# A change to a kernel

A Trainium2 kernel in raw Bass. Each change is traced through the code before it is run; then its result is given, and at the end why.

## The inputs

From the reference program:

~~~python
D_MODEL = 1024
BATCH = 1
SEQ = 256
DEPTH = 2
HEAD_DIM = 64
RET_HEADS = 4
RET_DK = 64
RET_DV = 128
DIL_HEADS = 4
SB_HEADS = 4
MIX_WIDTH = RET_HEADS * RET_DV + DIL_HEADS * HEAD_DIM + SB_HEADS * HEAD_DIM
IN_SIZES = (RET_HEADS * RET_DK, RET_HEADS * RET_DK, RET_HEADS * RET_DV, RET_HEADS * RET_DV,
            DIL_HEADS * HEAD_DIM, DIL_HEADS * HEAD_DIM, DIL_HEADS * HEAD_DIM,
            SB_HEADS * HEAD_DIM, SB_HEADS * HEAD_DIM, SB_HEADS * HEAD_DIM)
IN_WIDTH = sum(IN_SIZES)
D_FF = 2816
BLOCK = 128
RET_CHUNK = 128
WINDOWS = (128, 512, 2048)
DILATIONS = (1, 4, 16)
ROPE_THETA = 10000.0
ALPHA = (2.0 * DEPTH) ** 0.25
BETA = (8.0 * DEPTH) ** -0.25
LN_EPS = 1e-5
GN_EPS = 1e-6
FFN_RES = 0.5
N_MOD = 9
GRID_W = 64
CTX_LEN = 256
N_Q_HEADS = 8
N_KV_HEADS = 2
ATTN_WIDTH = N_Q_HEADS * HEAD_DIM
KV_WIDTH = N_KV_HEADS * HEAD_DIM
Q_BLOCK = 128
POOL_WINDOWS = (2, 4, 8, 16)
N_POOL_GROUPS = 4
POOL_GROUP_DIM = 128
CONV_WIDTH = D_MODEL
CONV_K = 3
def setup_inputs(seed=0):
    out = dict(first_inputs(seed))
    for name, value in second_inputs(seed + 1).items():
        if name != "x":
            out[name + "_2"] = value
    return out
def setup_inputs(seed=0):
    import zlib
    import numpy as np
    out = dict(_drawn_inputs(seed))
    spreads = {}
    factors = {'b_ada': 5.326,
     'ctx_2': 8.0,
     'c_ctx_2': 5.193,
     'b_mod_2': 8.0,
     'q_norm_g_2': 8.0,
     'k_norm_g_2': 8.0,
     'pool_scale_2': 8.0}
    for name, (base, spread) in spreads.items():
        noise = np.random.default_rng([zlib.crc32(name.encode()), seed]).standard_normal(out[name].shape)
        drawn = base * np.exp(spread * noise) if base else spread * noise
        out[name] = __import__('jax').numpy.asarray(drawn.astype(out[name].dtype))
    for name, factor in factors.items():
        out[name] = (out[name] * factor).astype(out[name].dtype)
    return out
~~~

## The kernel

This version passes the check below. Parts that the changes do not touch are left out, as marked.

~~~python
from contextlib import ExitStack
import numpy as np
import concourse.bass as bass
from concourse import mybir
F32 = mybir.dt.float32
R32 = mybir.dt.float32r
ALU = mybir.AluOpType
ACT = mybir.ActivationFunctionType
AX_X = mybir.AxisListType.X
P = 128
S = 256
TT = S // P
D = 1024
KC = D // P
FF = 2816
TILES = FF // P
STEP = 2 * P
PAIRS = (TILES - 2) // 4
LAYERS = 2
HD = 64
RDV = 128
NH = 4
IN_W = 3072
# ... lines 24 to 30 left out
RQ, RK, RV, RG, DQ, DK, DV, SQ, SK, SV = 0, 256, 512, 1024, 1536, 1792, 2048, 2304, 2560, 2816
# ... lines 32 to 36 left out
FIRST_JOBS = 2
JOBS_LAYER = 3 * PAIRS
assert FIRST_JOBS + LAYERS * JOBS_LAYER == JOBS
MIX_IN_USES = IN_W * D // (P * 2048)
# ... lines 41 to 47 left out
SLOTS = 12
# ... lines 49 to 55 left out
    def at(self, name, inst=0):
        return inst * len(self.names) + self.names.index(name) + 1
    def sig(self, name):
        assert self.names[self.next] == name, (self.names[self.next], name)
        self.next = (self.next + 1) % len(self.names)
        return self.s
# ... lines 62 to 109 left out
def build(nc, A, out):
    with ExitStack() as ctx:
# ... lines 112 to 126 left out
        W = sb("W", [P, SLOTS, 2048])
        tmp = sb("tmp", [P, TT, D])
        scr = sb("scr", [P, SCR])
# ... lines 130 to 132 left out
        uT = sb("uT", [P, KC, S])
        y_tok = tmp
# ... lines 135 to 155 left out
        stats = sb("stats", [P, 8, 6])
# ... lines 157 to 161 left out
        K = {n: sb("k_" + n, list(A[n].shape)) for n in CONSTS if n not in MIXER_ONLY}
        k_mixer = sb("k_mixer", [P, 2048])
        at = 0
# ... lines 165 to 171 left out
        psum = ctx.enter_context(nc.psum_tensor("psum", [P, 8, 512], F32))
        def part(of, at, *shape):
            n = int(np.prod(shape))
            v = of[:, at:at + n]
            names = "abcd"[:len(shape)]
            if len(shape) > 1:
                v = v.rearrange(f"p ({' '.join(names)}) -> p {' '.join(names)}", **dict(zip(names[:-1], shape)))
            return v
# ... lines 180 to 182 left out
        silu_g = part(att_0, 0, 2, S)
# ... lines 184 to 187 left out
        d_lo = part(parts, 10240, 2, D)
        u_hi = part(parts, 12288, KC, S)
        u_lo = part(parts, 14336, KC, S)
        h_hi = part(parts, 16384, 2, S)
# ... lines 192 to 197 stand in the diff
        stb_l = proj[:, :, SQ:SQ + 3 * P]
        rope_a, rope_b = gate_row[:, 0:512], gate_row[:, 512:1024]
        proj2 = carve(0, TT, MIX2_W)
# ... lines 201 to 225 left out
        conv_yT = uT
# ... lines 227 to 261 left out
        mod_taken = sem("mod_taken")
# ... lines 263 to 280 left out
        acc_t0 = sem("first_token_tile_summed")
        acc_half = sem("half_of_second_token_tile_summed")
# ... lines 283 to 288 left out
        qm_clean = sem("qm_zeroed_again")
        tr_pe = sem("turned_banks")
        tr_act = sem("uT_half_act")
# ... lines 292 to 300 stand in the diff
                      + sum([([f"T{n + 1}"] if n < 15 else []) + [f"V{n}"] + ([f"S{n + 3}"] if n < 13 else [])
                             for n in range(16)], [])
                      + ["yT0", "yT1", "out"])
        m2_act = steps("mix2_act", "c0 c1 p00 p01 p10 p11 rms p02 p12 kT q e0 e1 grp0 grp1 PT0".split()
# ... lines 305 to 307 left out
        cv_pe = steps("conv_pe", sum([[f"f{fb}a", f"f{fb}"] for fb in range(KC)], []) + ["out"])
        cv_act = steps("conv_act", [f"f{fb}" for fb in range(KC)])
        cv_dve = steps("conv_dve", [f"f{fb}" for fb in range(KC)])
# ... lines 311 to 314 left out
        r_dve = steps("router_dve", ["max", "aff", "slot", "sel"] + [f"g{k}" for k in (1, 3, 5, 7)] + ["rest"]
# ... lines 316 to 322 left out
        MIXIN_S, MIXOUT_S = (7, 0, 6, 1, 2), (3, 4, 5, 8)
# ... lines 324 to 326 left out
        before = {}
# ... lines 328 to 341 left out
        def _(sp):
            def mod_bias_row(job, first=False):
                if not first:
                    sp.wait_ge(mod_taken, job)
                sp.dma_start(mod_bias[0:97:32, :], A["mod_b"][ds(job, 1), :].rearrange("a (h n) -> (a h) n", h=4)
                             ).then_inc(bias_landed, 16)
            def mix_bias_row(job, n):
                sp.wait_ge(mod_taken, job - 1 if n else job)
# ... lines 350 to 374 left out
            def step_weights(l, k, parity, j, used, between=lambda: None):
# ... lines 376 to 378 left out
                for n in range(2):
                    src = A[names[n]][ds(l, 1), :, ds(j * STEP, STEP)]
# ... lines 381 to 384 left out
                src = A[names[2]][ds(l, 1), ds(j * STEP, STEP), :]
# ... lines 386 to 402 left out
            for l in range(LAYERS):
# ... lines 404 to 407 left out
                for u in range(MIX_USES):
# ... lines 409 to 418 left out
                    if u < MIX_IN_USES:
                        g, half = MIX_GROUPS[u // 2], u % 2
                        src = A["w_in"][ds(l, 1), 512 * half:512 * half + 512, 512 * g:512 * g + 512]
                        dst = part(W[:, s, :], 0, 4, 512)
                    else:
                        r0 = 256 * (u - MIX_IN_USES)
                        src = A["w_out"][ds(l, 1), r0:r0 + 256, :]
# ... lines 426 to 606 left out
        def _(pe):
            ident = K["ident"]
            def keep_running(bank, n):
                for _ in range(n):
                    pe.matmul(psum[:, bank, 0:256], ident[:, :], K["ones"][:, :].unsqueeze(1).to_broadcast([P, 2, P]),
                              start=True, stop=True, skip_group_check=True)
            def mod_quarter(job, done, c, bank=6, first=None):
# ... lines 614 to 617 left out
                if first is None:
                    pe.wait_ge(mod_landed[c % 2], job * 32 + 16 * (c // 2 + 1 - 2 * FIRST_JOBS))
# ... lines 620 to 628 left out
            def mod_sum(job, bank=6, acc=mod_acc):
                pe.wait_ge(mod_freed[1], job * 2 + 2)
                pe.wait_ge(mod_taken, job)
# ... lines 632 to 635 left out
            def turn(src, ready):
                for b in range(4):
                    for q in range(2):
                        for t in range(TT):
                            if b == 0 and q == 0:
                                pe.wait_ge(*ready(t))
                            c = P * (2 * b + q)
                            ins = pe.transpose(psum[:, 4 + b, S * q + P * t:S * q + P * t + P], src[:, t, c:c + P], ident[:, :])
                    ins.then_inc(tr_pe, 1)
            def turn_tile(ready, t):
                pe.wait_ge(pn_x, ready)
                for kc in range(KC):
                    c = P * (kc % 4)
                    ins = pe.transpose(psum[:, 4 + 2 * t + kc // 4, c:c + P], x_tok[:, t, P * kc:P * kc + P], ident[:, :])
                    if kc % 4 == 3:
                        ins.then_inc(tr_pe, 1)
            def turn_tiles(first, waits=None):
                for t in range(TT):
                    if waits:
                        keep_running(0 if t else 7, waits[t])
                    turn_tile(first + t, t)
                if waits:
                    keep_running(0, waits[2])
            def turned_first(inst, kc):
                if kc % 2 == 0:
                    pe.wait_ge(tr_first, 4 * UT_TURNS.index(inst) + kc // 2 + 1)
            def turned(inst):
                if inst in UT_TURNS:
                    pe.wait_ge(tr_first, 4 * UT_TURNS.index(inst) + 4)
                pe.wait_ge(tr_act, inst + 2)
                pe.wait_ge(tr_dve, inst + 2)
            def ffn(l, k):
# ... lines 668 to 681 left out
                def down(t, i=0):
                    pe.wait_ge(lo_d, f0 + i * 4 + (t + 1))
                    pe.wait_ge(dve_h, f0 + i * 4 + (t + 1))
                    for tt in range(TT):
                        for n, (h_, w) in enumerate(((h_hi, d_hi), (h_hi, d_lo), (h_lo, d_hi))):
                            for h in range(2):
                                ins = pe.matmul(psum[:, 2 * tt + h, :], h_[:, t % 2, P * tt:P * tt + P],
                                                w[:, t % 2, 512 * h:512 * h + 512], start=(t == 0 and n == 0),
                                                stop=(t == TILES - 1 and n == 2), skip_group_check=True)
                        if t == TILES - 1 and tt == 0:
                            ins.then_inc(acc_t0, 1)
# ... lines 693 to 696 left out
                with pe.Fori(0, PAIRS) as i:
                    for t in range(1, 5):
                        gate_up(t + 1, i)
                        if t == 3:
                            mod_sum(l * JOBS_LAYER + i + (FIRST_JOBS + 2 * PAIRS * k))
# ... lines 702 to 726 stand in the diff
                    pe.wait_ge(s_mixer_const, 16 * len(MIXER_ONLY))
                def slot(u):
                    s = MIX_S[u]
                    n = STEPS // 2 + 2 if s < 3 else MIX_S[:u + 1].count(s)
                    pe.wait_ge(landed[s], (l * LAYER_FILLS[s] + n) * 16)
                    return s
                def project(g, t, bank):
                    for kc in range(KC):
                        u = 2 * MIX_GROUPS.index(g) + kc // 4
                        s = slot(u) if kc % 4 == 0 else MIX_S[u]
                        ins = pe.matmul(psum[:, bank, :], uT[:, kc, P * t:P * t + P],
                                        part(W[:, s, :], 0, 4, 512)[:, kc % 4, :], start=(kc == 0), stop=(kc == KC - 1))
                    ins.then_inc(m_pe.sig(f"p{g}{t}"), 1)
                def row_sum(n):
                    mod_sum(l * JOBS_LAYER + (FIRST_JOBS + PAIRS + n), MIX_BANK[n], mix_acc[n])
                def heads_turned(g, bank):
# ... lines 743 to 747 left out
                    ins.then_inc(m_pe.sig(f"qk{g}"), 1)
                def scores(b):
# ... lines 750 to 759 left out
                    ins.then_inc(m_pe.sig(f"A{b}"), 1)
                def second(b):
                    kind, hb = ATT[b]
                    bk = psum[:, 4 + 2 * (b % 2):6 + 2 * (b % 2), :]
                    if kind == DIL:
                        pe.wait_ge(m_dve.s, m_dve.at(f"p{b}", l))
# ... lines 766 to 768 left out
                    else:
                        pe.wait_ge(m_dve.s, m_dve.at(f"lk{b}", l))
                        for hh in range(2):
                            lk = stb_z[:, hh, :]
                            pe.matmul(bk[:, hh, 0:3 * P], K["later"][:, :], lk, start=True, stop=False, skip_group_check=True)
                            ins = pe.matmul(bk[:, hh, P:S], K["ones"][:, :], lk[:, S:3 * P], start=False, stop=True,
                                            skip_group_check=True)
                    ins.then_inc(m_pe.sig(f"B{b}"), 1)
                def values(b):
                    kind, hb = ATT[b]
                    if kind == DIL:
                        pe.wait_ge(m_act.s, m_act.at(f"PT{b}", l))
                    elif kind == STB:
                        pe.wait_ge(m_dve.s, m_dve.at(f"am{b}", l))
                    else:
                        pe.wait_ge(m_dve.s, m_dve.at(f"r{b}", l))
                    for hh in range(2):
                        h, w = 2 * hb + hh, VW[kind]
# ... lines 787 to 793 stand in the diff
                        pe.matmul(o[1], pT[:, P:S], v[:, 0, :], start=True, stop=False)
                        ins = pe.matmul(o[1], pT[:, S:3 * P], v[:, 1, :], start=False, stop=True)
                    ins.then_inc(m_pe.sig(f"C{b}"), 1)
                project(3, 0, 4)
                project(3, 1, 5)
                project(4, 0, 6)
                row_sum(0)
                project(4, 1, 7)
                pe.wait_ge(m_act.s, m_act.at("ev30", l))
                project(5, 0, 4)
                row_sum(1)
                pe.wait_ge(m_act.s, m_act.at("ev40", l))
                pe.wait_ge(m_dve.s, m_dve.at("rot1", l))
                heads_turned(2, 6)
                pe.wait_ge(m_act.s, m_act.at("ev31", l))
                project(5, 1, 5)
                pe.wait_ge(m_act.s, m_act.at("ev41", l))
# ... lines 811 to 813 left out
                pe.wait_ge(m_act.s, m_act.at("ev51", l))
                heads_turned(4, 6)
                pe.wait_ge(m_dve.s, m_dve.at("qk3", l))
# ... lines 817 to 819 left out
                pe.wait_ge(m_act.s, m_act.at("qk4", l))
                pe.wait_ge(m_dve.s, m_dve.at("qk5", l))
# ... lines 822 to 824 left out
                pe.wait_ge(m_act.s, m_act.at("ev00", l))
# ... lines 826 to 829 left out
                pe.wait_ge(m_act.s, m_act.at("ev01", l))
                project(1, 1, 1)
                pe.wait_ge(mod_taken, l * JOBS_LAYER + (FIRST_JOBS + 2 * PAIRS - 2))
# ... lines 833 to 835 left out
                pe.wait_ge(m_act.s, m_act.at("ev10", l))
                project(2, 0, 0)
                pe.wait_ge(m_dve.s, m_dve.at("y0", l))
                values(2)
                pe.wait_ge(m_dve.s, m_dve.at("rot0", l))
                heads_turned(0, 4)
                heads_turned(1, 5)
                pe.wait_ge(m_act.s, m_act.at("ev11", l))
                row_sum(3)
                second(3)
                pe.wait_ge(m_act.s, m_act.at("qk0", l))
                pe.wait_ge(m_dve.s, m_dve.at("qk1", l))
                scores(4)
                pe.wait_ge(m_dve.s, m_dve.at("y1", l))
                keep_running(3, 3)
# ... lines 851 to 864 stand in the diff
                        pe.wait_ge(s_const, 16 * (len(CONSTS) - len(MIXER_ONLY)))
                        turn_tiles(1)
                        keep_running(3, 9)
                    if 4 * job + c == 7:
                        keep_running(3, 2)
                    mod_quarter(job, job, c, bank=job, first=job)
            for job in range(FIRST_JOBS):
                pe.wait_ge(mod_taken, job + 1)
                for h in range(2):
                    ins = pe.matmul(psum[:, 2, 8 * job + h:8 * job + 8:2], first_row[job][:, P * h:P * h + P], ident[:, 0:97:32],
                                    start=True, stop=True)
            ins.then_inc(pe_cols, 1)
            keep_running(3, 12)
# ... lines 878 to 889 left out
            pe.wait_ge(tr_act, 10)
            def in_slot(phase, s):
                pe.wait_ge(landed[s], slot_landed(phase, s))
                return s
            for t in range(TT):
# ... lines 895 to 899 left out
                ins.then_inc(m2_pe.sig(f"c{t}"), 1)
            turned(9)
            for t, b in ((0, 0), (0, 1), (1, 0), (1, 1), (0, 2), (1, 2)):
# ... lines 903 to 909 left out
                ins.then_inc(m2_pe.sig(f"p{t}{b}"), 1)
# ... lines 911 to 914 left out
            ins.then_inc(m2_pe.sig("kT"), 1)
# ... lines 916 to 919 left out
            ins.then_inc(m2_pe.sig("q"), 1)
            pe.wait_ge(s_const2, 16 * len(CONSTS2))
            for i in range(2):
# ... lines 923 to 926 left out
                ins.then_inc(m2_pe.sig(f"pool{i}"), 1)
            pe.wait_ge(m2_act.s, m2_act.at("q"))
            pe.wait_ge(m2_dve.s, m2_dve.at("q"))
            def qk2(n):
                h, t = n // 2, n % 2
                pe.matmul(psum[:, 4 + n % 2, :], qm[:, 2 * (h % 4) + h // 4, P * t:P * t + P], kT2[:, :],
                          start=True, stop=True).then_inc(m2_pe.sig(f"S{n}"), 1)
            def prob_turned(n):
# ... lines 935 to 937 left out
                ins.then_inc(m2_pe.sig(f"T{n}"), 1)
            qk2(0)
            qk2(1)
            for i in range(2):
# ... lines 942 to 945 left out
                ins.then_inc(m2_pe.sig(f"grp{i}"), 1)
            prob_turned(0)
            qk2(2)
            for n in range(16):
# ... lines 950 to 955 left out
                                       proj2[:, 0, 512 + kv:512 + kv + HD], proj2[:, 1, 512 + kv:512 + kv + HD])):
                    ins = pe.matmul(psum[:, t, HD * h:HD * h + HD], probT[:, n % 2, P * c:P * c + P], v,
                                    start=(c == 0), stop=(c == 3))
# ... lines 959 to 964 stand in the diff
                    for t in range(TT):
# ... lines 966 to 974 stand in the diff
                        keep_running(1, 1)
                    turn_tile(15 + 4 * layer + t, t)
                    if t:
                        keep_running(1, 3)
                        turned(10 + 2 * layer)
                    for kc in range(KC):
                        if t == 0:
                            turned_first(10 + 2 * layer, kc)
                        ins = pe.matmul(psum[:, 0, EXPERTS * t:EXPERTS * t + EXPERTS], uT[:, kc, P * t:P * t + P],
                                        part(w_router[:, layer, :], 0, KC, EXPERTS)[:, kc, :], start=(kc == 0), stop=(kc == KC - 1))
                ins.then_inc(r_pe.sig("logits"), 1)
                keep_running(1, 4)
                pe.wait_ge(r_dve.s, r_dve.at("aff", layer))
                for t in range(TT):
                    ins = pe.transpose(psum[0:EXPERTS, 5, P * t:P * t + P], routeT[:, t, EXPERTS:2 * EXPERTS], ident[:, :])
                ins.then_inc(r_pe.sig("affT"), 1)
                keep_running(1, 13)
                pe.wait_ge(r_dve.s, r_dve.at("slot", layer))
# ... lines 993 to 1005 left out
                def gate_up(e, first=False, extra=False):
                    pe.wait_ge(e_set, e + (EXPERTS * layer + 1))
                    for b in range(KC):
# ... lines 1009 to 1017 left out
                        for q in range(4):
                            ins = pe.matmul(psum[32 * q:32 * q + 32, 4, :].rearrange("p (g n) -> p g n", g=2),
                                            xe_now[:, b, :], w[:, :, q, :], start=(b == 0), stop=(b == KC - 1),
                                            skip_group_check=True)
# ... lines 1022 to 1086 left out
            for fb in range(KC):
                if fb >= 2:
                    pe.wait_ge(cv_dve.s, cv_dve.at(f"f{fb - 2}"))
                for n, p in ([(n, p) for p in range(3) for n in range(3)] if fb == 0 else
# ... lines 1091 to 1100 left out
                    o = psum[:, 4 + 2 * (fb % 2) + n // 2, S * (n % 2):S * (n % 2) + S]
                    for kc in range(KC):
                        ins = pe.matmul(o, w[:, kc, :], u[:, kc, :], start=(n != 1 and p == 0 and kc == 0),
                                        stop=(p == 2 and kc == KC - 1), skip_group_check=True)
# ... lines 1105 to 1113 stand in the diff
            copy = ACT.Identity
            def mod_row(job, row=mod_out):
# ... lines 1116 to 1127 stand in the diff
                    src = psum[:, 6, P * kc:P * kc + P]
                    ins = act.activation(uT[:, kc, P:S], src, copy, bias=u_shift[:, kc:kc + 1], scale=u_scale[:, kc:kc + 1])
                if split:
                    act.drain()
                    ins = act.activation(u_hi[:, 0:4, :], uT[:, 0:4, :], copy)
                ins.then_inc(tr_act, 1)
            def turn_first(inst, s):
                act.wait_ge(cols_ready, s + 1)
                for kc in range(KC // 2 if inst in SHARED_TURNS else KC):
                    if kc % 4 == 0:
                        act.wait_ge(tr_pe, inst * 4 + kc // 4 + 1)
                    src = psum[:, 4 + kc // 4, P * (kc % 4):P * (kc % 4) + P]
                    ins = act.activation(uT[:, kc, 0:P], src, copy, bias=u_shift[:, kc:kc + 1], scale=u_scale[:, kc:kc + 1])
# ... lines 1141 to 1175 left out
            def ffn(l, k, then=None):
# ... lines 1177 to 1184 left out
                def silu(t, i=0):
# ... lines 1186 to 1188 left out
                    act.activation(silu_g[:, t % 2, :], psum[:, 4 + t % 2, 0:S], ACT.Silu).then_inc(act_silu, 1)
# ... lines 1190 to 1204 left out
            def mixer(l):
                if l == 0:
                    act.wait_ge(s_mixer_const, 16 * len(MIXER_ONLY))
                def evacuate(g, t, bank):
                    act.wait_ge(m_pe.s, m_pe.at(f"p{g}{t}", l))
                    act.activation(proj[:, t, 512 * g:512 * g + 512], psum[:, bank, :], copy).then_inc(m_act.sig(f"ev{g}{t}"), 1)
                def row_out(n):
                    mod_row(l * JOBS_LAYER + (FIRST_JOBS + PAIRS + n))
                def heads(g, bank):
                    kind, hb = g // 2, g % 2
                    bk = psum[:, bank, :]
                    act.wait_ge(m_pe.s, m_pe.at(f"qk{g}", l))
# ... lines 1217 to 1219 left out
                    act.activation(kT[:, 2 * kind + hb, :], bk[:, S:2 * S], copy).then_inc(m_act.sig(f"qk{g}"), 1)
                def exps(b):
                    act.wait_ge(m_dve.s, m_dve.at(f"max{b}", l))
# ... lines 1223 to 1226 left out
                    ins.then_inc(m_act.sig(f"exp{b}"), 1)
                def logs(b):
                    act.wait_ge(m_dve.s, m_dve.at(f"na{b}", l))
                    act.activation(stb_l, stb_l, ACT.Exp)
                    act.drain()
                    act.activation(stb_l, stb_l, ACT.Ln, bias=K["ones"][:, 0:1]).then_inc(m_act.sig(f"ln{b}"), 1)
                def p_turned(b):
                    act.wait_ge(m_pe.s, m_pe.at(f"B{b}", l))
                    act.activation(dil_pT, psum[:, 4 + 2 * (b % 2):6 + 2 * (b % 2), 0:3 * P], copy
                                   ).then_inc(m_act.sig(f"PT{b}"), 1)
                def stick(b):
                    act.wait_ge(m_dve.s, m_dve.at(f"s{b}", l))
                    act.activation(att[b % 2], att[b % 2], ACT.Exp).then_inc(m_act.sig(f"a{b}"), 1)
# ... lines 1240 to 1252 left out
                evacuate(0, 1, 1)
                logs(1)
                p_turned(0)
                evacuate(1, 0, 0)
                exps(2)
                stick(1)
                evacuate(1, 1, 1)
                p_turned(2)
                logs(3)
                act.wait_ge(m_pe.s, m_pe.at("C2", l))
                evacuate(2, 0, 0)
# ... lines 1264 to 1275 stand in the diff
            high_gate_up(0, 0, 0)
            mod_row(1, first_row[1])
            act.wait_ge(s_const, 16 * (len(CONSTS) - len(MIXER_ONLY)))
            act.wait_ge(zeroed, 3)
            for l in range(LAYERS):
                if l == 0:
                    turn_first(0, 0)
                    turn_tiles(0, 0, split=True)
                    high_gate_up(0, 0, 1)
                else:
                    norm_turn(3, 4, split=True)
# ... lines 1287 to 1297 left out
            for b in range(4):
                if b == 2:
                    root(5, 0)
                act.wait_ge(tr_pe, 4 * 8 + b + 1)
# ... lines 1302 to 1305 left out
            ins.then_inc(tr_act, 1)
# ... lines 1307 to 1309 left out
            for t in range(TT):
                act.wait_ge(m2_pe.s, m2_pe.at(f"c{t}"))
                act.activation(ctx_kv[:, t, :], psum[:, t, 0:256], copy).then_inc(m2_act.sig(f"c{t}"), 1)
            def columns_out(t, b):
                c, w = ((0, 512), (512, 256), (768, 512))[b]
                act.wait_ge(m2_pe.s, m2_pe.at(f"p{t}{b}"))
                act.activation(proj2[:, t, c:c + w], psum[:, 3 * t + b, 0:w], copy).then_inc(m2_act.sig(f"p{t}{b}"), 1)
# ... lines 1317 to 1320 left out
            act.activation(stats[:, 0:4, :], stats[:, 0:4, :], ACT.Sqrt).then_inc(m2_act.sig("rms"), 1)
            for t in range(TT):
                columns_out(t, 2)
            act.wait_ge(m2_pe.s, m2_pe.at("kT"))
            act.activation(kT2[:, :], psum[:, 4, :], copy).then_inc(m2_act.sig("kT"), 1)
            act.wait_ge(m2_pe.s, m2_pe.at("q"))
# ... lines 1327 to 1337 left out
            for n in range(16):
                if n < 15:
                    exp2(n + 1)
                if n == 0:
                    for i in range(2):
                        act.wait_ge(m2_pe.s, m2_pe.at(f"grp{i}"))
# ... lines 1344 to 1346 left out
                act.wait_ge(m2_pe.s, m2_pe.at(f"T{n}"))
                act.activation(probT[:, n % 2, :], psum[:, 6 + n % 2, :], copy).then_inc(m2_act.sig(f"PT{n}"), 1)
            act.wait_ge(m2_pe.s, m2_pe.at("yT0"))
            act.activation(uT[:, 0:2, :], part(psum[:, 4, :], 0, 2, S), copy).then_inc(m2_act.sig("yT0"), 1)
# ... lines 1351 to 1390 left out
            def conv_rounded(fb, n):
# ... lines 1392 to 1397 left out
                if at >= 5:
                    act.wait_ge(cv_pe.s, cv_pe.at(f"f{(at - 5) // 3}a" if (at - 5) % 3 == 0 else f"f{(at - 5) // 3}"))
                act.activation(conv_hi[at % 5], conv_weight(fb, n), copy).then_inc(conv_high, 1)
# ... lines 1401 to 1403 left out
            for fb in range(KC):
# ... lines 1405 to 1407 left out
                act.wait_ge(cv_pe.s, cv_pe.at(f"f{fb}"))
                if fb >= 2:
                    act.wait_ge(cv_dve.s, cv_dve.at(f"f{fb - 2}"))
                bk = psum[:, 4 + 2 * (fb % 2), :]
                act.activation(conv_c[:, fb % 2, :], bk[:, S:2 * S], copy)
                act.activation(conv_b[:, fb % 2, :], bk[:, 0:S], copy).then_inc(cv_act.sig(f"f{fb}"), 1)
# ... lines 1414 to 1418 left out
        def _(dve):
            mul, add, sub = ALU.mult, ALU.add, ALU.subtract
            def mod_blocks(job, done, b0, b1, acc=mod_acc):
                for b in range(b0, b1):
# ... lines 1423 to 1425 left out
                    if kk == 0 or b == b0:
                        dve.wait_ge(mod_landed[c % 2], job * 32 + 16 * (c // 2 + 1 - 2 * FIRST_JOBS))
# ... lines 1428 to 1436 left out
            def mod_row(job, ready, bank=6, row=None, bias=mod_bias, odd=0):
# ... lines 1438 to 1445 left out
                dve.tensor_tensor(row[:, :], psum[:, bank, 0:256], bias[:, :], add).then_inc(mod_taken, 1)
            def columns(s, evacuated=None):
# ... lines 1448 to 1453 left out
                    dve.drain()
                    dve.tensor_tensor(u_shift[:, :], u_shift[:, :], shift_c[:, :], add).then_inc(cols_ready, 1)
                else:
# ... lines 1457 to 1468 stand in the diff
                    for kc in range(KC // 2, KC):
                        ins = dve.tensor_scalar(uT[:, kc, 0:P], psum[:, 5, P * (kc % 4):P * (kc % 4) + P],
                                                u_scale[:, kc:kc + 1], u_shift[:, kc:kc + 1], mul, add)
                        if kc % 2:
                            ins.then_inc(tr_first, 1)
                dve.wait_ge(tr_pe, inst * 4 + 4)
                for kc in range(KC // 2, KC):
                    src = psum[:, 7, P * (kc % 4):P * (kc % 4) + P]
                    ins = dve.tensor_scalar(uT[:, kc, P:S], src, u_scale[:, kc:kc + 1], u_shift[:, kc:kc + 1], mul, add)
                if split:
                    between()
                    dve.wait_ge(tr_first, 4 * UT_TURNS.index(inst) + 4)
                    dve.drain()
                    ins = dve.tensor_copy(u_hi[:, 4:8, :], uT[:, 4:8, :])
                ins.then_inc(tr_dve, 1)
                if split:
                    dve.drain()
                    for h in (1, 0):
                        if h == 0:
                            dve.wait_ge(tr_act, inst + 2)
# ... lines 1489 to 1633 left out
            def mixer(l):
# ... lines 1635 to 1664 left out
                def weighted(b):
# ... lines 1666 to 1671 left out
                    ins.then_inc(m_dve.sig(f"p{b}"), 1)
                def dil_out(b):
                    dve.wait_ge(m_pe.s, m_pe.at(f"C{b}", l))
# ... lines 1675 to 1682 left out
                    ins.then_inc(m_dve.sig(f"y{b}"), 1)
                def neg_abs(b):
                    dve.wait_ge(m_pe.s, m_pe.at(f"A{b}", l))
                    dve.tensor_scalar(stb_z, pair(b), HD ** -0.5, None, mul)
                    dve.drain()
                    dve.scalar_tensor_tensor(stb_l, stb_z, -1.0, stb_z, mul, ALU.min).then_inc(m_dve.sig(f"na{b}"), 1)
# ... lines 1689 to 1691 left out
                def keeps(b):
                    dve.wait_ge(m_act.s, m_act.at(f"ln{b}", l))
# ... lines 1694 to 1697 left out
                    mask_own(stb_z).then_inc(m_dve.sig(f"lk{b}"), 1)
                def sticks(b):
                    dve.wait_ge(m_pe.s, m_pe.at(f"B{b}", l))
                    dve.tensor_tensor(att[b % 2], att[b % 2], pair(b), add).then_inc(m_dve.sig(f"s{b}"), 1)
                def stick_mask(b):
                    dve.wait_ge(m_act.s, m_act.at(f"a{b}", l))
                    mask_own(att[b % 2]).then_inc(m_dve.sig(f"am{b}"), 1)
                def stick_out(b):
                    dve.wait_ge(m_pe.s, m_pe.at(f"C{b}", l))
                    c = P * (b // 2)
                    dve.tensor_copy(y_tok[:, :, 768 + c:768 + c + P], part(psum[:, 3, :], 0, TT, S)[:, :, c:c + P]
                                    ).then_inc(m_dve.sig(f"y{b}"), 1)
                def decayed(b):
                    dve.wait_ge(m_pe.s, m_pe.at(f"A{b}", l))
                    h = 2 * ATT[b][1]
                    dve.tensor_tensor(att[b % 2][:, :, 0:S], pair(b)[:, :, 0:S], K["decay"][:, h:h + 2, :], mul)
                    dve.tensor_tensor(att[b % 2][:, :, S:3 * P], pair(b)[:, :, S:3 * P], K["decay"][:, h:h + 2, 0:P], mul
                                      ).then_inc(m_dve.sig(f"r{b}"), 1)
# ... lines 1716 to 1745 left out
                decayed(4)
                stick_mask(3)
                decayed(5)
                stick_out(3)
# ... lines 1750 to 1756 stand in the diff
                dve.drain()
                dve.tensor_scalar(rstd[:, :], mv[:, :, 1], GN_EPS, None, add).then_inc(m_dve.sig("gn_var"), 1)
                dve.wait_ge(m_act.s, m_act.at("gn_sqrt", l))
                dve.reciprocal(rstd[:, :], rstd[:, :])
                dve.drain()
# ... lines 1762 to 1773 stand in the diff
            dve.wait_ge(cond_sig, 1)
            dve.tensor_tensor(cvec[:, 0, :, :], cvec[:, 0, :, :], cvec[:, 1, :, :], mul)
            dve.drain()
# ... lines 1777 to 1780 left out
            for job in range(FIRST_JOBS):
# ... lines 1782 to 1786 left out
            for l in range(LAYERS):
                s = 3 * l
                turn_tiles(4 * l, split=True, between=(lambda: None) if l else (lambda: low_gate_up(0, 0, 0)))
                if l == 0:
                    low_gate_up(0, 0, 1)
                    dve.wait_ge(mod_stored, 16 * FIRST_JOBS)
# ... lines 1793 to 1806 left out
                if l == LAYERS - 1:
                    dve.engine_nop().then_inc(tr_dve, 1)
# ... lines 1809 to 1847 left out
            dve.wait_ge(m2_pe.s, m2_pe.at("q"))
# ... lines 1849 to 1853 left out
            for i in range(2):
                dve.wait_ge(m2_pe.s, m2_pe.at(f"pool{i}"))
# ... lines 1856 to 1874 left out
            def experts(layer):
                X = slice(0, EXPERTS)
# ... lines 1877 to 1889 left out
                src, dst = route[X, 0, :], route[X, 1, :]
                for r in range(CAP // 8):
# ... lines 1892 to 1895 left out
                    src, dst = dst, route[X, 1 + (r + 1) % 2, :]
# ... lines 1897 to 1900 left out
                dve.tensor_tensor(route[X, 3, :], route[X, 3, :], route[X, 1, :], mul).then_inc(r_dve.sig("slot"), 1)
# ... lines 1902 to 2034 left out
~~~

## The check

Each version is built for the chip and then run in the instruction-level simulator with its race detector on. The run must end, and the outputs must be finite and agree with the reference within bounds. A version can fail by a data race, a semaphore race, a deadlock, NaN or inf, wrong values, a read of memory that it has not written, or a refusal by the build. The simulator fills memory that was never written with NaN and refuses most reads of bytes that still belong to an earlier tile. The race detector takes semaphore waits and drains, with what follows from them, as order. Queue order serves between TensorE's matmuls and transposes, except in the row-tile case below; on another engine it does not order a compute instruction's write after an earlier compute instruction's read, whatever the distance. It also counts as data races, when nothing orders them, two engines on one PSUM bank and 32-partition quadrant, reads included; two matmuls from different row tiles of one tiling mode into one bank and quadrant; and two Pool instructions in which different Q7 cores both read or both write the same 16 partitions, the cores being counted from each operand's start partition. A wait on an engine's compute instruction covers its earlier compute instructions. Most reads of SBUF or PSUM bytes last written under another tensor's name are refused, padding included.

## Change 1, to the kernel above

~~~diff
--- before.py
+++ after.py
@@ -192,6 +192,7 @@
         h_lo = part(parts, 16896, 2, S)
         proj = carve(0, TT, IN_W)
         kT = carve(6144, 6, S)
+        y_back = kT[:, 2:6, :]
         att = [part(att_0, 0, 2, 3 * P), y_tok[:, :, 0:3 * P]]
         dil_pT = proj[:, :, RG:RG + 3 * P]
         stb_z = proj[:, :, DQ:DQ + 3 * P]
@@ -292,9 +293,9 @@
         tr_dve = sem("uT_half_dve")
         s_out = sem("out_stored")
         m_pe = steps("mixer_pe", "p30 p31 p40 p41 p50 qk2 p51 qk3 p00 qk4 qk5 A0 p01 A1 B0 p10 C0 A2 B1 p11 C1 A3 B2 p20 C2 "
-                     "qk0 qk1 B3 A4 C3 A5 C4 C5 p21 out".split())
+                     "qk0 qk1 B3 A4 C3 A5 p21 C4 C5 out".split())
         m_act = steps("mixer_act", "ev30 ev31 ev40 ev41 ev50 qk2 ev51 ev00 qk4 exp0 ev01 ln1 PT0 ev10 exp2 a1 ev11 PT2 ln3 "
-                      "ev20 qk0 a3 gn_sqrt ev21 silu_g".split())
+                      "ev20 qk0 a3 ev21 silu_g gn_sqrt".split())
         m_dve = steps("mixer_dve", "rot1 qk3 qk5 max0 p0 na1 rot0 lk1 max2 s1 y0 am1 p2 y1 na3 lk3 y2 qk1 s3 r4 am3 r5 y3 "
                       "gn_var y".split())
         m2_pe = steps("mix2_pe", "c0 c1 p00 p01 p10 p11 p02 p12 kT q pool0 pool1 S0 S1 grp0 grp1 T0 S2".split()
@@ -702,25 +703,12 @@
                         down(t, i)
                 down(TILES - 1)
                 pe.wait_ge(mod_taken, l * JOBS_LAYER + (FIRST_JOBS + PAIRS + 2 * PAIRS * k))
-            def times_rows(src, slots, between=lambda: None):
-                at = []
-                for tt in range(TT):
-                    for kc in range(KC):
-                        if tt == 0 and kc % 2 == 0:
-                            at.append(slots(kc // 2))
-                        w = part(W[:, at[kc // 2], :], 0, 2, D)
-                        for h in range(2 - tt):
-                            ins = pe.matmul(psum[:, 2 * tt + h, :], src[:, kc, P * tt:P * tt + P],
-                                            w[:, kc % 2, 512 * h:512 * h + 512], start=(kc == 0), stop=(kc == KC - 1),
-                                            skip_group_check=True)
-                    if tt == 0:
-                        ins.then_inc(acc_t0, 1)
-                        between()
-                ins.then_inc(acc_half, 1)
-                for kc in range(KC):
+            def times_rows(src, at, t, blocks, order, halves=(0, 1)):
+                for kc in blocks:
                     w = part(W[:, at[kc // 2], :], 0, 2, D)
-                    ins = pe.matmul(psum[:, 3, :], src[:, kc, P:S], w[:, kc % 2, 512:D], start=(kc == 0), stop=(kc == KC - 1),
-                                    skip_group_check=True)
+                    for h in halves:
+                        ins = pe.matmul(psum[:, 2 * t + h, :], src(kc)[:, P * t:P * t + P], w[:, kc % 2, 512 * h:512 * h + 512],
+                                        start=(kc == order[0]), stop=(kc == order[-1]), skip_group_check=True)
                 return ins
             def mixer(l):
                 if l == 0:
@@ -787,7 +775,7 @@
                         pT = dil_pT[:, hh, :] if kind == DIL else att[b % 2][:, hh, :]
                         v = proj[:, :, VCOL[kind] + w * h:VCOL[kind] + w * h + w]
                         if kind == RET:
-                            o = [psum[:, t, w * h:w * h + w] for t in range(TT)]
+                            o = [psum[:, 4 + t, w * h:w * h + w] for t in range(TT)]
                         else:
                             o = [psum[:, 1 + kind, S * t + w * h:S * t + w * h + w] for t in range(TT)]
                         pe.matmul(o[0], pT[:, 0:P], v[:, 0, :], start=True, stop=True)
@@ -851,14 +839,36 @@
                 values(3)
                 scores(5)
                 pe.wait_ge(m_act.s, m_act.at("ev20", l))
-                pe.wait_ge(mod_taken, l * JOBS_LAYER + (FIRST_JOBS + 2 * PAIRS - 1))
+                project(2, 1, 0)
+                pe.wait_ge(m_dve.s, m_dve.at("r5", l))
+                pe.wait_ge(m_dve.s, m_dve.at("y3", l))
+                def y_turned(kc):
+                    for q in range(2):
+                        for t in range(TT):
+                            ins = pe.transpose(psum[:, 6 + kc // 2 % 2, S * q + P * t:S * q + P * t + P],
+                                               y_tok[:, t, P * (kc + q):P * (kc + q) + P], ident[:, :])
+                    ins.then_inc(tr_pe, 1)
+                def y_now(kc):
+                    return y_back[:, kc - 4, :] if kc >= 4 else uT[:, kc, :]
+                y_turned(4)
+                y_turned(6)
                 values(4)
                 values(5)
-                project(2, 1, 4)
-                keep_running(7, 8)
-                turn(y_tok, lambda t: (m_dve.s, m_dve.at("y", l)))
-                turned(l * 4 + 2)
-                times_rows(uT, lambda u: slot(MIX_IN_USES + u), lambda: row_sum(4)).then_inc(m_pe.sig("out"), 1)
+                order = (4, 5, 6, 7, 0, 1, 2, 3)
+                at = {u: slot(MIX_IN_USES + u) for u in range(4)}
+                pe.wait_ge(mod_taken, l * JOBS_LAYER + (FIRST_JOBS + 2 * PAIRS - 1))
+                pe.wait_ge(tr_act, l * 4 + 4)
+                times_rows(y_now, at, 0, (4, 5, 6, 7), order)
+                times_rows(y_now, at, 1, (4, 5), order)
+                pe.wait_ge(m_dve.s, m_dve.at("y", l))
+                y_turned(0)
+                y_turned(2)
+                times_rows(y_now, at, 1, (6, 7), order)
+                pe.wait_ge(tr_dve, l * 4 + 4)
+                times_rows(y_now, at, 0, (0, 1, 2, 3), order).then_inc(acc_t0, 1)
+                row_sum(4)
+                times_rows(y_now, at, 1, (0, 1, 2, 3), order, (0,)).then_inc(acc_half, 1)
+                times_rows(y_now, at, 1, (0, 1, 2, 3), order, (1,)).then_inc(m_pe.sig("out"), 1)
             for job in range(FIRST_JOBS):
                 for c in range(4):
                     if 4 * job + c == 6:
@@ -959,6 +969,9 @@
                 ins.then_inc(m2_pe.sig(f"V{n}"), 1)
                 if n < 13:
                     qk2(n + 3)
+            order = (4, 5, 6, 7, 0, 1, 2, 3)
+            at = {u: in_slot("out", MIXOUT_S[u]) for u in (2, 3)}
+            times_rows(lambda kc: uT[:, kc, :], at, 1, (4, 5, 6, 7), order)
             pe.wait_ge(m2_dve.s, m2_dve.at("y"))
             for b in range(2):
                 for q in range(2):
@@ -966,9 +979,13 @@
                         c = P * (2 * b + q)
                         ins = pe.transpose(psum[:, 4 + b, S * q + P * t:S * q + P * t + P], proj2[:, t, c:c + P], ident[:, :])
                 ins.then_inc(m2_pe.sig(f"yT{b}"), 1)
+            times_rows(lambda kc: uT[:, kc, :], at, 0, (4, 5, 6, 7), order)
             pe.wait_ge(m2_act.s, m2_act.at("yT0"))
             pe.wait_ge(m2_dve.s, m2_dve.at("yT1"))
-            times_rows(uT, lambda u: in_slot("out", MIXOUT_S[u])).then_inc(m2_pe.sig("out"), 1)
+            at.update({u: in_slot("out", MIXOUT_S[u]) for u in (0, 1)})
+            times_rows(lambda kc: uT[:, kc, :], at, 0, (0, 1, 2, 3), order).then_inc(acc_t0, 1)
+            times_rows(lambda kc: uT[:, kc, :], at, 1, (0, 1, 2, 3), order, (0,)).then_inc(acc_half, 1)
+            times_rows(lambda kc: uT[:, kc, :], at, 1, (0, 1, 2, 3), order, (1,)).then_inc(m2_pe.sig("out"), 1)
             def experts(layer):
                 for t in range(TT):
                     if t:
@@ -1105,9 +1122,14 @@
                     if (n, p) == (0, 2):
                         ins.then_inc(cv_pe.sig(f"f{fb}a"), 1)
                 ins.then_inc(cv_pe.sig(f"f{fb}"), 1)
-            keep_running(0, 6)
+            at = {u: in_slot("cout", u) for u in range(4)}
+            conv_out = lambda kc: conv_yT[:, kc, :]
+            pe.wait_ge(cv_dve.s, cv_dve.at("f5"))
+            times_rows(conv_out, at, 0, range(6), range(KC))
             pe.wait_ge(cv_dve.s, cv_dve.at("f7"))
-            times_rows(conv_yT, lambda u: in_slot("cout", u)).then_inc(cv_pe.sig("out"), 1)
+            times_rows(conv_out, at, 0, (6, 7), range(KC)).then_inc(acc_t0, 1)
+            times_rows(conv_out, at, 1, range(KC), range(KC), (0,)).then_inc(acc_half, 1)
+            times_rows(conv_out, at, 1, range(KC), range(KC), (1,)).then_inc(cv_pe.sig("out"), 1)
             experts(1)
         @block.scalar
         def _(act):
@@ -1116,12 +1138,6 @@
                 act.wait_ge(mod_taken, job + 1)
                 act.dma_start(mod_rows[ds(job, 1), :].rearrange("a (h n) -> (a h) n", h=4), row[0:97:32, :]
                               ).then_inc(mod_stored, 16)
-            def turn(inst):
-                for b in range(2):
-                    act.wait_ge(tr_pe, inst * 4 + (b + 1))
-                    for q in range(2):
-                        ins = act.activation(uT[:, 2 * b + q, :], psum[:, 4 + b, S * q:S * q + S], copy)
-                ins.then_inc(tr_act, 1)
             def turn_tiles(inst, s, split=False):
                 act.wait_ge(tr_pe, inst * 4 + 3)
                 for kc in range(KC // 2):
@@ -1264,12 +1280,14 @@
                 heads(0, 4)
                 stick(3)
                 row_out(3)
+                evacuate(2, 1, 0)
+                for b in range(2):
+                    act.wait_ge(tr_pe, (l * 4 + 2) * 4 + b + 1)
+                    ins = act.activation(y_back[:, 2 * b:2 * b + 2, :], part(psum[:, 6 + b, :], 0, 2, S), copy)
+                ins.then_inc(tr_act, 1)
+                act.activation(proj[:, :, RG:RG + 512], proj[:, :, RG:RG + 512], ACT.Silu).then_inc(m_act.sig("silu_g"), 1)
                 act.wait_ge(m_dve.s, m_dve.at("gn_var", l))
                 act.activation(rstd[:, :], rstd[:, :], ACT.Sqrt).then_inc(m_act.sig("gn_sqrt"), 1)
-                evacuate(2, 1, 4)
-                act.drain()
-                act.activation(proj[:, :, RG:RG + 512], proj[:, :, RG:RG + 512], ACT.Silu).then_inc(m_act.sig("silu_g"), 1)
-                turn(l * 4 + 2)
             act.wait_ge(s_cvec, 16)
             act.activation(cvec[:, 1, :, :], cvec[:, 0, :, :], ACT.Sigmoid).then_inc(cond_sig, 1)
             mod_row(0, first_row[0])
@@ -1457,12 +1475,6 @@
                     dve.tensor_copy(u_shift[:, :], psum[:, 2, 0:KC])
                     dve.tensor_scalar(u_scale[:, :], psum[:, 2, KC:2 * KC], 1.0, None, add).then_inc(cols_ready, 1)
                 dve.drain()
-            def turn(inst):
-                for b in (2, 3):
-                    dve.wait_ge(tr_pe, inst * 4 + (b + 1))
-                    for q in range(2):
-                        ins = dve.tensor_copy(uT[:, 2 * b + q, :], psum[:, 4 + b, S * q:S * q + S])
-                ins.then_inc(tr_dve, 1)
             def turn_tiles(inst, split=False, between=lambda: None):
                 if inst in SHARED_TURNS:
                     dve.wait_ge(tr_pe, inst * 4 + 2)
@@ -1750,7 +1762,7 @@
                 dve.wait_ge(m_pe.s, m_pe.at("C5", l))
                 for t in range(TT):
                     for h in range(NH):
-                        dve.bn_stats(stats[:, NH * t + h, :], psum[:, t, RDV * h:RDV * h + RDV])
+                        dve.bn_stats(stats[:, NH * t + h, :], psum[:, 4 + t, RDV * h:RDV * h + RDV])
                 dve.drain()
                 for n in range(2 * NH):
                     dve.bn_aggr(mv[:, n, :], stats[:, n, :])
@@ -1762,12 +1774,15 @@
                 for t in range(TT):
                     for h in range(NH):
                         n = NH * t + h
-                        dve.tensor_scalar(y_tok[:, t, RDV * h:RDV * h + RDV], psum[:, t, RDV * h:RDV * h + RDV],
+                        dve.tensor_scalar(y_tok[:, t, RDV * h:RDV * h + RDV], psum[:, 4 + t, RDV * h:RDV * h + RDV],
                                           mv[:, n, 0:1], rstd[:, n:n + 1], sub, mul)
                 dve.drain()
                 dve.wait_ge(m_act.s, m_act.at("silu_g", l))
                 dve.tensor_tensor(y_tok[:, :, 0:512], y_tok[:, :, 0:512], proj[:, :, RG:RG + 512], mul).then_inc(m_dve.sig("y"), 1)
-                turn(l * 4 + 2)
+                for b in range(2):
+                    dve.wait_ge(tr_pe, (l * 4 + 2) * 4 + b + 3)
+                    ins = dve.tensor_copy(uT[:, 2 * b:2 * b + 2, :], part(psum[:, 6 + b, :], 0, 2, S))
+                ins.then_inc(tr_dve, 1)
                 mixer_blocks(4)
             for sem_ in (hi_gu, hi_d, lo_gu, lo_d, pe_gu, pe_down, act_silu, dve_h, tr_act, tr_dve, pe_mod):
                 dve.engine_nop().then_inc(sem_, 1)
~~~

### Trace

1. The diff, hunk by hunk.
 - `y_back = kT[:, 2:6, :]`: a new view of four kT blocks.
 - Step lists: `p21` moves after `A5`, and `gn_sqrt` moves after `ev21 silu_g`.
 - PE `times_rows`: now takes blocks, order and halves; banks 2t+h.
 - `values`: RET output moves from banks 0,1 to 4,5.
 - PE mixer tail: `project(2, 1, 0)`, `y_turned` into banks 6,7, and split products.
 - PE second mixer and conv: split products, `keep_running(0, 6)` removed.
 - ACT: `turn` removed. The tail is evacuate to RG, two y_back copies, Silu, Sqrt. The `act.drain()` is gone.
 - DVE: `turn` removed, bn_stats and normalisation read banks 4,5, and two copies fill uT blocks 0..3.

2. Do the step names still follow issue order? PE issues `scores(5)`, `project(2,1,0)`, `values(4)`, `values(5)`, and the list has `A5 p21 C4 C5 out`. ACT issues ev20, qk0, a3, ev21, silu_g, gn_sqrt, as listed. DVE keeps `r5 y3 gn_var y`. The assertion in `sig` holds.

3. Turn counts at l=0: the instance is 2. `y_turned(4)`, (6), (0), (2) raise tr_pe to 9, 10, 11, 12. ACT waits for 9 and 10, DVE for 11 and 12. ACT and DVE each increment once, and PE waits for tr_act 4 and tr_dve 4, the same `inst + 2` that `turned` used. At l=1 the counts are 25..28 and 8. No increment is missing.

4. Can the turns hit a live bank? A5 lies in banks 6,7, and `r5` is waited for before `y_turned(4)` writes bank 6 (4//2 % 2 = 0) and `y_turned(6)` bank 7. The second pair reuses 6,7 after `pe.wait_ge(tr_act, l * 4 + 4)`, which is attached to ACT's last read of bank 7 and covers the read of bank 6. The sources are ready too: y_tok 512:1024 comes from y0..y3, and `y3` is waited for. Columns 0:512 are turned after `y`.

5. RET values in banks 4,5: A4 was there, and `values(4)` waits for `r4`, DVE's read of it. `values(5)` uses columns 256:512 of the same banks. DVE reads them after C5. Every group is closed before the next starts in that bank. The next visible transposes avoid 4,5, so nothing overwrites the statistics' source before `y`.

6. Bank 0: p20 is evacuated (`ev20` waited for), then p21 is written there. Could `times_rows` overwrite p21 before ACT has read it? ACT's evacuate precedes the y_back copy whose increment is tr_act 4, so the wait covers it. Bank 1: mod_taken >= l*15 + 11 (PAIRS = 5) covers row job 10, `row_sum(3)`. MIX_BANK is left out. Banks 2,3 were read by y2 and y3, which are covered.

7. Accumulation at t=0: kc 4..7, then 0..3, with start at 4 and stop at 3. At t=1: 4,5, then 6,7, then 0..3 for bank 2, then for bank 3. The start clears only its own bank, as the Trainium skill's PSUM page says of the zero region. Block kc takes weight half kc%2 of slot kc//2, the 256-row piece. acc_t0 follows both t=0 banks, and acc_half follows bank 2. Each keeps one increment. The arithmetic is complete.

8. y_back ownership: kT blocks 2..5 belong to the DIL and STB pairs (`2 * kind + hb`). Their last readers are scores up to A3, before tr_pe 9. RET uses blocks 0 and 1. ACT writes all four before PE reads. Whether a following FFN split reuses those bytes before `out` lies in lines left out, so no finding rests on it.

9. Cycles: ACT needs tr_pe 10 before tr_act. PE reaches both turns after r5 and y3, which need p21 in no way. C4 and C5 are issued before PE waits for tr_act, so DVE reaches gn_var, ACT reaches Sqrt, and DVE reaches `y`. `row_sum(4)` stands after tr_dve, and DVE then runs `mixer_blocks(4)`. This closes without a cycle. The bodies of the SP fills are left out.

10. ACT tail, neighbour by neighbour. The first write is `act.activation(proj[:, t, 512 * g:512 * g + 512], psum[:, bank, :], copy)` with g=2, t=1: proj columns 1024:1536 of token tile 1. Next come two waits on tr_pe with two copies from banks 6,7 into y_back. Then comes Silu, input and output `proj[:, :, RG:RG + 512]`, with RG = 1024. It reads and rewrites exactly the bytes of ev21. The old text had `act.drain()` directly between them, and the new text has none.

11. Does a semaphore path order it instead? ACT's later waits before Silu are for tr_pe 9 and 10. Those increments belong to PE transposes, which follow PE waits on ev20, r5 and y3. None waits for ev21: r5 needs A5, and y3 needs C3. The first PE wait that covers ev21 is tr_act 4, after the turns, and no ACT wait before Silu depends on it. So knowledge of ev21's completion does not come back to ACT. The Silu of tile 0 is different: ev20 is waited for by PE before p21, and ACT has waited for p21, so that half is ordered.

12. Could the two intervening copies serve? The Trainium skill's vector page measures one intervening DVE op removing a stale read, and says that an unsynchronised same-engine read after write is unsafe. It gives no such guarantee for ACT, whose page reports back-to-back ACTIVATEs overlapping. The check takes waits and drains as order. In-place work elsewhere, such as Exp then Ln on stb_l, has its drain. The pair is unordered by the stated rule. Some doubt remains over distance, since the check stresses distance only for a write after a read.

13. Second mixer: products 4..7 at t=1 use banks 2,3. The `yT` steps fill uT 0..3 and `grp` is issued before PT0. The lines that use grp are omitted. Banks 0,1 hold V output and are written only after `y`. Conv: `f5` covers uT blocks 0..5, `f7` the last two, and banks 0,1 are apart from 4..7. No fault is visible there.

14. Weighing: the bank moves, counts and accumulation order close. What remains is ev21's write of proj RG at t=1 against Silu's read and write of it, with the drain removed and no returning semaphore. It occurs in both layers, first at l=0. The forecast is a data race on that region. The main reservation is that the detector may accept ACT queue order across two intervening instructions.

Verdict before the run: it fails with a data race (chance of passing: 42 in 100).

### Result

The version failed with a data race.

~~~text
RaceCondition: Single-core race (core 0)
READ(scr) without proper synchronization with prior op WRITE(scr) which is Activation instruction #162, but this READ is only synchronized with Activation instructions through #160.
Prior Instruction I-6052 : ACT Activation wait:S[mixer_pe]>=32 out=[dt.float32@scr_set+4096:[[7680, 128], [1, 512]]] in=[dt.float32@psum_set:[[4096, 128], [1, 512]], 0, 1, 0] func=ActivationFunctionType.Identity  update:S[mixer_act]++1
Current Instruction I-6057 : ACT Activation out=[dt.float32@scr_set+1024:[[7680, 128], [3072, 2], [1, 512]]] in=[dt.float32@scr_set+1024:[[7680, 128], [3072, 2], [1, 512]], 0, 1, 0] func=ActivationFunctionType.Silu  update:S[mixer_act]++1
~~~

## Trying a fix

Steps 10 and 11 found it: I-6052 is `ev21` (mixer_pe>=32 is `p21`), Activation #162; I-6057 is the Silu, synchronized only through #160. The removed `act.drain()` is the fault; it must stand between `ev21` and the Silu, here directly before the Silu.

~~~diff
--- before.py
+++ after.py
@@ -1286,4 +1286,5 @@
                     ins = act.activation(y_back[:, 2 * b:2 * b + 2, :], part(psum[:, 6 + b, :], 0, 2, S), copy)
                 ins.then_inc(tr_act, 1)
+                act.drain()
                 act.activation(proj[:, :, RG:RG + 512], proj[:, :, RG:RG + 512], ACT.Silu).then_inc(m_act.sig("silu_g"), 1)
                 act.wait_ge(m_dve.s, m_dve.at("gn_var", l))
~~~

The drain orders both the Silu's read and its rewrite after `ev21`, in both layers. It changes no count and waits only for Activation instructions already issued, so it adds no cycle. The remaining risk is a second fault hidden by the first: the early products in the second mixer and the convolution rest on left-out lines, as do the bank of `row_sum(4)` and the reuse of slots. The printed waits make a pass likely. Chance of passing: 82 in 100.

The patched version passed the check.

The run confirms that the one drain closes the reported race and that no second fault shows in this check; the patched version was not run on a chip. It cures the fault and keeps the change. The drain also waits for the two y_back copies, whose bytes the Silu does not touch. "must stand between" is too strong: an ACT wait on `m_act` for `ev21` would also order the pair.

## Why change 1 failed

The rule comes from the check: waits and drains, with what follows from them, count as order, and ACT queue order does not cover a read of an earlier write. Before the change, the drain between evacuation and Silu protected these bytes.

Chip harm is unclear: the Trainium skill's VectorE page measures consecutive ops, one intervening DVE op removed the stale read, and two ACT copies stand here.

The trace in hindsight. The cause was reached: steps 10 and 11 decided it. Step 11 holds, and so does step 10 but for its word "exactly": the Silu covers the bytes of `ev21` and also those of tile 0, which step 11 sets apart.

The result settles step 12's doubt: two intervening ACT instructions do not count as order for this check. The patched version's pass supports the closures in steps 3 to 9 for the simulator only. Steps 6, 8, 9 and 13 noted or leaned on left-out lines (MIX_BANK, later use of those bytes, SP fills, grp).

To carry over. When instructions on an engine other than TensorE are reordered and a drain goes with it, match each access against the earlier accesses of that engine to the same bytes, where either is a write. Then check whether a drain still stands between the two, or a wait that follows from the completion of the earlier access or of a later compute instruction on that engine.
